# A change to a kernel

A Trainium2 kernel in raw Bass. Each change is traced through the code before it is run; then its result is given, and at the end why.

## The inputs

From the reference program:

~~~python
D_MODEL = 1024
BATCH = 1
SEQ = 256
DEPTH = 2
CHUNK = 64
Q_BLOCK = 128
NORM_EPS = 1e-6
NEG_INF = -1e30
N_EVEN = (DEPTH + 1) // 2
N_ODD = DEPTH // 2
RWKV_HEAD_DIM = 64
RWKV_WIDTH = D_MODEL // 2
RWKV_HEADS = RWKV_WIDTH // RWKV_HEAD_DIM
DECAY_LORA = 64
ICLR_LORA = 64
GATE_LORA = 160
RWKV_GN_EPS = 1e-5 * RWKV_HEAD_DIM
RWKV_SPLITS = (RWKV_WIDTH, 2 * RWKV_WIDTH, 3 * RWKV_WIDTH,
               3 * RWKV_WIDTH + DECAY_LORA, 3 * RWKV_WIDTH + DECAY_LORA + ICLR_LORA)
RWKV_COLS = 3 * RWKV_WIDTH + DECAY_LORA + ICLR_LORA + GATE_LORA
S5_WIDTH = D_MODEL - RWKV_WIDTH
S5_GROUP = 16
S5_GROUPS = S5_WIDTH // S5_GROUP
S5_STATE = 64
S5_DT_MIN = 1e-3
S5_DT_MAX = 1e-1
IN_COLS = RWKV_COLS + S5_WIDTH
MIX_WIDTH = RWKV_WIDTH + S5_WIDTH
DIFF_HEAD_DIM = 64
DIFF_V_DIM = 2 * DIFF_HEAD_DIM
DIFF_HEADS = D_MODEL // DIFF_V_DIM
DIFF_WIDTH = DIFF_HEADS * DIFF_V_DIM
MEM_LEN = 256
MEM_HEADS = 4
MEM_HEAD_DIM = D_MODEL // MEM_HEADS
D_FF = 2816
N_EXPERTS = 8
TOP_K = 2
def setup_inputs(seed=0):
    out = dict(first_inputs(seed))
    for name, value in second_inputs(seed + 1).items():
        if name != "x":
            out[name + "_2"] = value
    return out
def setup_inputs(seed=0):
    import zlib
    import numpy as np
    out = dict(_drawn_inputs(seed))
    spreads = {}
    factors = {'norm_xattn': 4.273,
     'norm_mem': 4.042,
     'xa_q_gain': 4.222,
     'xa_k_gain': 3.902,
     'rw_k_k': 8.0,
     's5_lam_re': 64.0,
     's5_b_glu': 2.932,
     'da_lam_q1': 4.105,
     'norm1_g_2': 5.443,
     'q_norm_g_2': 48.912,
     'k_norm_g_2': 44.296,
     'sg_norm_g_2': 64.0,
     'norm2_g_2': 21.605,
     'moe_b_router': 4.763,
     'sg_b_2': 8.0}
    for name, (base, spread) in spreads.items():
        noise = np.random.default_rng([zlib.crc32(name.encode()), seed]).standard_normal(out[name].shape)
        drawn = base * np.exp(spread * noise) if base else spread * noise
        out[name] = jnp.asarray(drawn.astype(out[name].dtype))
    for name, factor in factors.items():
        out[name] = (out[name] * factor).astype(out[name].dtype)
    return out
~~~

## The kernel

This version passes the check below. Parts that the changes do not touch are left out, as marked.

~~~python
import math
from contextlib import ExitStack
import numpy as np
import concourse.bass as bass
# ... lines 5 to 10 stand in the diff
D, S, M, P = 1024, 256, 256, 128
KT = D // P
CH = 256
# ... lines 14 to 18 left out
SP_ = 16
FF, FFE, NE = 2816, 3584, 8
RING, HALVES = 3, 4
# ... lines 22 to 92 left out
    at, out = 0, {}
# ... lines 94 to 98 left out
LAYER_AT, _ = offsets(LAYER_WIDTHS)
SMALL_W = LAYERS_AT + 2 * LAYER_W
def shape_constants():
# ... lines 102 to 106 left out
    row = (pos // 64).astype(f)[:, None] * inv
# ... lines 108 to 110 left out
    turn = np.zeros((P, P), f)
# ... lines 112 to 118 left out
    return {
# ... lines 120 to 125 left out
        "cos": np.cos(ang), "sin": np.sin(ang), "turn": turn,
        "dup": np.concatenate(dup, 1), "dupturn": np.concatenate([x @ turn for x in dup], 1),
# ... lines 128 to 137 stand in the diff
                  "fetch": 0, "half": 0}
        self.loops = []
        self.labels = []
    def enter(self, turn, per):
        self.loops.append((turn, per, dict(self.n)))
    def leave(self, turns):
        _, per, start = self.loops.pop()
        for k, n in self.n.items():
            assert n == start[k] + per.get(k, 0), (k, n - start[k], per)
            self.n[k] = start[k] + turns * per.get(k, 0)
    def value(self, k, offset=0, scale=1):
        v = (self.n[k] + offset) * scale
        for turn, per, _ in self.loops:
# ... lines 151 to 153 left out
    def add(self, k, by=1):
        self.n[k] += by
    def step(self, what):
        self.labels.append(what)
        self.add("meet")
        return self.value("meet", scale=3)
def build(nc, small, const, x_t, mem_t, w, out_t):
    ctx = ExitStack()
    with ctx:
        def sb(name, shape, dtype=F32):
            return ctx.enter_context(nc.sbuf_tensor(name, shape, dtype))
        def sem(name):
            return ctx.enter_context(nc.semaphore(name))
        ring = sb("ring", [P, RING, KT * 288])
        w_hi = sb("w_hi", [P, HALVES, 1024], F32R)
        w_lo = sb("w_lo", [P, HALVES, 1024], F32R)
        x_hi = sb("x_hi", [P, KT, S], F32R)
        x_lo = sb("x_lo", [P, KT, S], F32R)
        act_hi = sb("act_hi", [P, 2, 2, S], F32R)
        act_lo = sb("act_lo", [P, 2, 2, S], F32R)
        small_sb = sb("small_sb", [P, SMALL_W])
        const_sb = sb("const_sb", [P, CONST_W])
        layer_sb = sb("layer_sb", [P, LAYER_W])
        h = sb("h", [P, KT, S])
# ... lines 178 to 184 stand in the diff
            return small_sb[:, at + a:at + (width if b is None else b)]
        def lay(name, a=0, b=None):
            at, width = LAYER_AT[name]
            return layer_sb[:, at + a:at + (width if b is None else b)]
        def cst(name, a=0, b=None):
            at, width = CONST_AT[name]
            return const_sb[:, at + a:at + (width if b is None else b)]
        def slot(i, n=1):
            return arena[:, i:i + n, :].rearrange("p a b -> p (a b)")
        def tiles(ap, n=S):
            return ap.rearrange("p (t n) -> p t n", n=n)
        def flat(t):
            return t[:, :, :].rearrange("p a b -> p (a b)")
        def banks(b, n=1):
            return ps[:, b:b + n, :].rearrange("p a b -> p (a b)")
        def scalars(ap, shape):
            return ap.unsqueeze(2).to_broadcast(shape)
        def repeated(ap, shape):
            return ap.unsqueeze(1).to_broadcast(shape)
# ... lines 204 to 212 left out
        def silu_buf(f):
            return tiles(slot(5)[:, (f % 2) * 512:(f % 2) * 512 + 512])
        def gate_conv(f):
# ... lines 216 to 223 stand in the diff
        shift_tmp = tiles(slot(4, 3))
        R_, K_, V_, G_, A_, LW_, CL_, KK_ = (slot(i) for i in range(8))
# ... lines 226 to 250 left out
        loaded = sem("loaded")
        mem_loaded = sem("mem_loaded")
        arrived = [sem(f"arrived{i}") for i in range(RING)]
        hi_ready = sem("hi_ready")
        lo_ready = sem("lo_ready")
        half_used = sem("half_used")
        chunk_used = sem("chunk_used")
        evacuated = sem("evacuated")
        met = sem("met")
        passed = sem("passed")
        silu_done = sem("silu_done")
# ... lines 262 to 272 stand in the diff
            for turn, per, _ in at.loops:
                assert per.get(key, 0) % RING == 0
# ... lines 275 to 281 left out
        def stream(sp, at, src, width=CH, rows=KT):
            n = at.n["chunk"]
            s_, arr, _ = chunk_place(at)
            if n >= RING:
                sp.wait_ge(chunk_used, at.value("chunk", 1 - RING))
            dst = ring[:, s_, 0:rows * width].rearrange("p (k n) -> p k n", n=width)
            sp.dma_start(dst, src.rearrange("(k p) n -> p k n", p=P)).then_inc(arr, 16)
            at.add("chunk")
# ... lines 290 to 296 left out
        def stream_ff(sp, at, gate, up, down):
            for f in range(FF_STEPS):
                stream(sp, at, gate[:, f * CH:(f + 1) * CH])
                stream(sp, at, up[:, f * CH:(f + 1) * CH])
# ... lines 301 to 338 stand in the diff
            sp.dma_start(small_sb[:, :], small).then_inc(loaded, 16)
# ... lines 340 to 353 left out
            for l in range(2):
                stream_columns(sp, at, w["w_in_2"][l], 0, 2 * D)
                stream_columns(sp, at, w["w_out_2"][l], 0, D)
                up = w["ffn_w_up_2"][l]
# ... lines 358 to 361 left out
        mm = nc.tensor.matmul
        def next_chunk(pe, at, k_tiles=KT, width=CH):
# ... lines 364 to 366 left out
        def used(last, at):
            last.then_inc(chunk_used, 1)
            at.add("chunk")
        def next_half(pe, at, half, width=CH):
            pe.wait_ge(lo_ready, at.value("half", scale=2) + (half + 1))
            i = half_slot(at, half)
            return [w_[:, i, :].rearrange("p (k n) -> p k n", n=width) for w_ in (w_hi, w_lo)]
        def half_done(last, at, half):
            if half == 0:
                last.then_inc(half_used, 1)
# ... lines 377 to 379 left out
        def three(o, lhs, rhs, start=False, stop=False):
            mm(o, lhs[0], rhs[0], start=start, stop=False)
            mm(o, lhs[0], rhs[1], start=False, stop=False)
            return mm(o, lhs[1], rhs[0], start=False, stop=stop)
        def pe_project(pe, at, n, token=False):
            for c in range(n):
                if c >= 4:
                    pe.wait_ge(evacuated, at.value("evac", -3))
                for half in range(2):
                    ws = next_half(pe, at, half)
                    for i in range(2):
                        o = ps[:, c % 4, i * S:(i + 1) * S]
                        cs = slice(i * P, (i + 1) * P)
# ... lines 393 to 425 left out
        def pe_norm(pe, at, sq=mix, table="ones", groups=1, per=KT):
# ... lines 427 to 450 left out
        def ff_steps(eng, at, steps, per_pair, step, looped=True):
# ... lines 452 to 466 left out
        def pe_ff(pe, at, steps, looped=True):
# ... lines 468 to 481 left out
            def down(f):
                pe.wait_ge(act_ready, at.value("act", 1))
                for half in range(2):
                    ws = next_half(pe, at, half, D)
                    for o in range(KT):
                        cs = slice(o * P, (o + 1) * P)
                        last = three(banks(4, 4)[:, o * S:(o + 1) * S], (ws[0][:, 0, cs], ws[1][:, 0, cs]),
                                     (act_hi[:, f % 2, half, :], act_lo[:, f % 2, half, :]))
                    half_done(last, at, half)
                at.add("act")
            def step(f):
                gate_up(f)
                down(f - 1)
            gate_up(0)
            f = ff_steps(pe, at, steps, {"chunk": 6, "half": 6, "act": 2}, step, looped)
# ... lines 497 to 505 left out
        def pe_softmax(pe, at, units, unit=lambda u: u):
# ... lines 507 to 754 left out
        def pe_second_mixer(pe, at):
# ... lines 756 to 763 left out
            for g in range(2):
                cs = slice(g * S, (g + 1) * S)
# ... lines 766 to 772 left out
            pe.wait_ge(met, at.step("turned features, gating products"))
# ... lines 774 to 777 left out
            for qb in range(2):
# ... lines 779 to 792 left out
                pe.drain().then_inc(met, 1)
# ... lines 794 to 820 stand in the diff
            pe_project(pe, at, 6)
            pe_project_raw(pe, at, 288, 288)
# ... lines 823 to 828 left out
            pe_ff(pe, at, FF_STEPS)
            pe_norm(pe, at)
# ... lines 831 to 838 stand in the diff
                pe.wait_ge(met, at.step("the layer's small inputs"))
                pass_loop(pe, at)
# ... lines 841 to 848 left out
        def activate(o, i, func, **kw):
            return nc.scalar.activation(o, i, func, **kw)
        def copy(o, i, **kw):
            return nc.scalar.activation(o, i, ACT.Copy, **kw)
        def evac_one(eng, at, c, copy_out):
            eng.wait_ge(chunk_used, at.value("chunk", 1))
# ... lines 855 to 857 left out
        def evac_raw(act, at, copy_out):
# ... lines 859 to 861 left out
            act.wait_ge(met, at.step("projection copied out"))
            pass_loop(act, at)
        def leave_raw(dve, at):
# ... lines 865 to 867 left out
            dve.wait_ge(met, at.step("projection copied out"))
            pass_loop(dve, at)
        def split_hi(act, at, free=False):
# ... lines 871 to 879 left out
        def split_lo(dve, at):
            s_ = at.n["fetch"] % RING
            for half in range(2):
                i = half_slot(at, half)
                dve.wait_ge(hi_ready, at.value("half", scale=2) + (half + 1))
# ... lines 885 to 888 left out
        def act_project(act, at, n, copy_out=None, ahead=0):
# ... lines 890 to 900 left out
            act.wait_ge(met, at.step("projection copied out"))
            pass_loop(act, at)
        def dve_project(dve, at, n, copy_out=None, ahead=0):
# ... lines 904 to 914 left out
            dve.wait_ge(met, at.step("projection copied out"))
            pass_loop(dve, at)
        def act_root(act, o, i, scale, eps):
# ... lines 918 to 925 stand in the diff
            act.wait_ge(met, at.step("squares"))
            pass_loop(act, at)
            act.drain().then_inc(met, 1)
            act.wait_ge(met, at.step("sums of squares"))
            pass_loop(act, at)
            act_root(act, rstd[:, 0:groups * S], banks(4, 4)[:, 0:groups * S], 1.0 / dim, cst("eps"))
            if more:
                more()
            act.drain().then_inc(met, 1)
            act.wait_ge(met, at.step("roots"))
            pass_loop(act, at)
            act.drain().then_inc(met, 1)
            act.wait_ge(met, at.step("normed"))
            pass_loop(act, at)
        def act_softmax(act, at, scale, units):
# ... lines 941 to 944 left out
            act.wait_ge(met, at.step("scores less their maxima"))
# ... lines 946 to 959 left out
            act.wait_ge(met, at.step("transposes copied out"))
# ... lines 961 to 979 left out
        def act_ff(act, at, steps, convolved=False):
# ... lines 981 to 993 left out
            def step(f):
                split_hi(act, at)
                if not convolved:
                    silu(f - 1)
                split_hi(act, at)
                if convolved:
                    silu(f - 1)
                split_hi(act, at)
            f = ff_steps(act, at, steps, {"chunk": 6, "fetch": 6, "half": 6, "act": 2, "silu": 2}, step, not convolved)
# ... lines 1003 to 1152 left out
        def act_second_mixer(act, at):
# ... lines 1154 to 1164 left out
            act.wait_ge(met, at.step("turned features, gating products"))
# ... lines 1166 to 1169 left out
            for _ in range(2):
# ... lines 1171 to 1173 left out
                pass_loop(act, at)
                act.drain().then_inc(met, 1)
# ... lines 1176 to 1196 stand in the diff
            act_project(act, at, 6, lambda c, b: copy(z12[:, 2 * c:2 * c + 2, :], tiles(b)), 2)
            def lora_in(c, b):
# ... lines 1199 to 1208 left out
            act_ff(act, at, FF_STEPS)
# ... lines 1210 to 1218 stand in the diff
                act.wait_ge(met, at.step("the layer's small inputs"))
# ... lines 1220 to 1225 left out
        def tt(dve, o, a, b, op):
            nc.vector.tensor_tensor(o, a, b, op)
            dve.drain()
        def ts(dve, o, a, s1, s2=None, op0=ALU.mult, op1=None):
            nc.vector.tensor_scalar(o, a, s1, s2, op0, *([op1] if op1 is not None else []))
            dve.drain()
        def stt(dve, o, a, s, b, op0, op1):
            nc.vector.scalar_tensor_tensor(o, a, s, b, op0, op1)
            dve.drain()
        MUL, ADD, SUB = ALU.mult, ALU.add, ALU.subtract
        def split_x(dve):
# ... lines 1237 to 1243 stand in the diff
            nc.vector.tensor_tensor(sq[:, 0:n, :], src[:, 0:n, :], src[:, 0:n, :], MUL)
            if before:
                before()
# ... lines 1247 to 1258 stand in the diff
            pass_loop(dve, at)
            for t in range(n):
# ... lines 1261 to 1267 stand in the diff
                after()
# ... lines 1269 to 1271 left out
        def dve_residual(dve, at, n=4, ahead=0):
            dve_project(dve, at, n, ahead=ahead, copy_out=lambda c, b: nc.vector.tensor_tensor(h[:, 2 * c:2 * c + 2, :], tiles(b),
                                                                  h[:, 2 * c:2 * c + 2, :], ADD))
        def dve_softmax(dve, at, biased=None, lam=None):
# ... lines 1276 to 1286 left out
            dve.wait_ge(met, at.step("scores less their maxima"))
# ... lines 1288 to 1295 left out
            if lam is not None:
                second = total.rearrange("p (a c b) -> p a c b", c=2, b=2)[:, :, 1, :]
# ... lines 1298 to 1339 left out
        def dve_step(dve, at, f, gate=None, taps=None):
            split_lo(dve, at)
            if taps:
                dve_act(dve, at, f - 1, gate, taps, lambda: split_lo(dve, at))
            else:
                dve_act(dve, at, f - 1, gate)
                split_lo(dve, at)
            split_lo(dve, at)
        def dve_act(dve, at, f, gate=None, taps=None, between=None):
# ... lines 1349 to 1370 left out
        def dve_ff_end(dve, at, f, gate=None, taps=None):
            dve_act(dve, at, f, gate, taps)
            split_lo(dve, at)
            at.add("chunk")
            dve.drain().then_inc(met, 1)
            dve.wait_ge(met, at.step("down products"))
            pass_loop(dve, at)
            nc.vector.tensor_tensor(flat(h), banks(4, 4), flat(h), ADD)
            dve.drain().then_inc(met, 1)
            dve.wait_ge(met, at.step("residual"))
            pass_loop(dve, at)
# ... lines 1382 to 1641 left out
        def dve_second_mixer(dve, at):
# ... lines 1643 to 1651 left out
            dve_norm(dve, at, qk, qk, lambda t: lay("gq") if t < 4 else lay("gk"), 5, 1,
                     before=gating_squares, after=gating_normed)
            dve.drain().then_inc(met, 1)
            dve.wait_ge(met, at.step("turned features, gating products"))
# ... lines 1656 to 1674 left out
            for qb in range(2):
# ... lines 1676 to 1682 left out
                    split_x(dve)
                dve.drain().then_inc(met, 1)
# ... lines 1685 to 1731 stand in the diff
            dve_project(dve, at, 6, ahead=2)
# ... lines 1733 to 1739 left out
            f = ff_steps(dve, at, FF_STEPS, {"chunk": 6, "fetch": 6, "half": 6, "act": 2, "silu": 2},
                         lambda f: dve_step(dve, at, f))
            dve_ff_end(dve, at, f)
# ... lines 1743 to 1761 stand in the diff
                dve.drain().then_inc(met, 1)
                dve.wait_ge(met, at.step("the layer's small inputs"))
# ... lines 1764 to 1775 left out
        places = [Place(), Place(), Place()]
# ... lines 1777 to 1788 left out
        for other in places[1:]:
            for n, (a, b) in enumerate(zip(places[0].labels, other.labels)):
# ... lines 1791 to 1798 stand in the diff
    names = list(WIDTHS) + [f"{n}_{l}" for l in range(2) for n in LAYER_WIDTHS]
# ... lines 1800 to 1802 left out
    arrays = {
        "small": np.ascontiguousarray(np.concatenate([packed[n] for n in names], 1)),
        "const": np.concatenate([np.asarray(v, np.float32) for v in shape_constants().values()], 1),
# ... lines 1806 to 1811 stand in the diff
def kernel(**inputs):
# ... lines 1813 to 1821 left out
~~~

## The check

Each version is built for the chip and then run in the instruction-level simulator with its race detector on. The run must end, and the outputs must be finite and agree with the reference within bounds. A version can fail by a data race, a semaphore race, a deadlock, NaN or inf, wrong values, a read of memory that it has not written, or a refusal by the build. The simulator fills memory that was never written with NaN and refuses most reads of bytes that still belong to an earlier tile.

## Change 1, to the kernel above

~~~diff
--- before.py
+++ after.py
@@ -5,6 +5,7 @@
 from concourse import mybir
 F32 = mybir.dt.float32
 F32R = mybir.dt.float32r
+I32 = mybir.dt.int32
 ALU = mybir.AluOpType
 ACT = mybir.ActivationFunctionType
 AX = mybir.AxisListType.X
@@ -128,10 +129,38 @@
         "dist": np.abs(q - k).reshape(P, 2 * S),
         "hidden": np.where(k // 64 <= q // 64, 0.0, -BIG).reshape(P, 2 * S),
         "rev": np.broadcast_to(NE - np.arange(NE), (P, NE)),
+        "earlier": p[:, None] < p[None, :], "places": np.broadcast_to(np.arange(P), (P, P)),
+        "number": np.broadcast_to(np.arange(NE), (P, NE)),
         "eps": np.full((P, 1), 1e-6), "gn_eps": np.full((P, 1), 1e-5 * 64),
     }
 CONST_AT, CONST_W = offsets({n: v.shape[1] for n, v in shape_constants().items()})
-FF_STEPS, MOE_STEPS = FF // CH, NE * FFE // CH
+FF_STEPS = FF // CH
+EXTRA = 3
+SLOTS = NE + EXTRA
+WIDE = 512
+PER_SLOT = FFE // WIDE
+TURNS = SLOTS * PER_SLOT
+PIECES = 6 * TURNS
+RAWS, SPLITS = 4, 4
+def first_piece(g):
+    return 6 * g - 2 if g else 0
+def down_piece(g):
+    return 6 * g + 8 if g < TURNS - 1 else PIECES - 2
+def side_order():
+    out = [("turn", 0, 0), ("gather", 0, 0), ("gather", 0, 1)]
+    for s in range(SLOTS):
+        if s + 1 < SLOTS:
+            out += [("turn", s + 1, 0), ("gather", s + 1, 0), ("gather", s + 1, 1)]
+        if s:
+            out += [("scatter", s - 1, part) for part in range(4)]
+    return out + [("scatter", SLOTS - 1, part) for part in range(4)]
+SIDE_AT = {which: n + 1 for n, which in enumerate(side_order())}
+def expert_pieces(gate, up, down):
+    def columns(m):
+        return m.reshape(NE, 2, 4, P, PER_SLOT, WIDE).transpose(0, 4, 1, 3, 2, 5)
+    rows = down.reshape(NE, PER_SLOT, 2, 2, P, D).transpose(0, 1, 2, 4, 3, 5)
+    parts = [m.reshape(NE, PER_SLOT, 2, P, 2048) for m in (columns(gate), columns(up), rows)]
+    return np.concatenate(parts, 2).reshape(NE * 6 * PER_SLOT * P, 2048)
 class Place:
     def __init__(self):
         self.n = {"meet": 0, "chunk": 0, "evac": 0, "act": 0, "silu": 0, "conv": 0,
@@ -178,7 +207,21 @@
         mix = sb("mix", [P, KT, S])
         rstd = sb("rstd", [P, 2048])
         tiny = sb("tiny", [P, 272])
+        arena_at = nc.sbuf_base
         arena = sb("arena", [P, 18, 1024])
+        def over(name, at, shape, dtype=F32):
+            return nc.alloc_sbuf_tensor_at(name, shape, dtype, offset=arena_at + at)
+        more_hi = over("more_hi", 0, [P, 2, 2048], F32R)
+        more_lo = over("more_lo", 16384, [P, 2, 2048], F32R)
+        more_raw = over("more_raw", 32768, [P, 2048])
+        y_hi = over("y_hi", 40960, [P, D], F32R)
+        y_lo = over("y_lo", 45056, [P, D], F32R)
+        sel = over("sel", 49152, [P, 2, 2, P])
+        sel_t = over("sel_t", 51200, [P, 3, S], F32R)
+        prod = over("prod", 54272, [P, 2, WIDE])
+        silu = over("silu", 58368, [P, 2, WIDE])
+        route = over("route", 62464, [P, 256])
+        extra_expert = over("extra_expert", 63488, [P, 8], I32)
         ps = ctx.enter_context(nc.psum_tensor("ps", [P, 8, 512], F32))
         def sm(name, a=0, b=None):
             at, width = SMALL_AT[name]
@@ -216,8 +259,18 @@
             return tiles(slot(6)[:, (f % 2) * 512:(f % 2) * 512 + 512])
         def up_conv(f):
             return tiles(slot(7)[:, (f % 2) * 512:(f % 2) * 512 + 512])
-        gate_rep = slot(6, 2).rearrange("p (b e n) -> p b e n", b=2, n=P)
-        gate_bc = tiles(slot(8, 2))
+        x_tok = rstd[:, :].rearrange("p (b n) -> p b n", b=2)
+        rank_col = route[:, 0:2 * SLOTS].rearrange("p (b s) -> p b s", b=2)
+        gate_col = route[:, 32:32 + 2 * SLOTS].rearrange("p (b s) -> p b s", b=2)
+        gate_row = route[:, 64:67]
+        def raw_piece(n):
+            r = n % RAWS
+            return ring[:, r, 0:2048] if r < RING else more_raw[:, :]
+        def split_piece(n):
+            b = n % SPLITS
+            if b < 2:
+                return [t[:, 2 * b:2 * b + 2, :].rearrange("p a n -> p (a n)") for t in (w_hi, w_lo)]
+            return [t[:, b - 2, :] for t in (more_hi, more_lo)]
         def by64(ap):
             return ap.rearrange("p (j n) -> p j n", n=C)
         z12, zg = tiles(slot(0, 3)), tiles(slot(3)[:, 0:3 * S])
@@ -262,11 +315,28 @@
         conv_done = sem("conv_done")
         act_ready = sem("act_ready")
         result_ready = sem("result_ready")
+        arena_free = sem("arena_free")
+        slots_known = sem("slots_known")
+        piece_arrived = [sem(f"piece_arrived{i}") for i in range(RAWS)]
+        piece_hi = sem("piece_hi")
+        piece_lo = sem("piece_lo")
+        piece_used = sem("piece_used")
+        gate_silu = sem("gate_silu")
+        prod_done = sem("prod_done")
+        turned = sem("turned")
+        turned_hi = sem("turned_hi")
+        turned_lo = sem("turned_lo")
+        y_high = sem("y_high")
+        y_out = sem("y_out")
+        sel_built = sem("sel_built")
+        side_done = sem("side_done")
+        side_high = sem("side_high")
+        side_free = sem("side_free")
         stored = sem("stored")
         def pass_loop(eng, at):
             if at.loops:
                 eng.sem_inc(passed, 1)
-        SECOND = 14 + 16 + 3 * FF_STEPS + 16 + 16 + 3 * MOE_STEPS
+        SECOND = 14 + 16 + 3 * FF_STEPS + 16 + 16
         def chunk_place(at, key="chunk"):
             n = at.n[key]
             value = 16 * (n // RING + 1)
@@ -301,38 +371,34 @@
                 if f:
                     stream(sp, at, down[(f - 1) * CH:f * CH, :], D, 2)
             stream(sp, at, down[(FF_STEPS - 1) * CH:FF_STEPS * CH, :], D, 2)
-        EXPERT_PAIRS = FFE // CH // 2
-        def expert_loops(eng, at, per_pair, body, last=EXPERT_PAIRS):
-            parts = ((0, 1, 1, EXPERT_PAIRS), (1, NE - 1, 0, EXPERT_PAIRS), (NE - 1, NE, 0, last))
-            for e0, e1, j0, j1 in parts:
-                n = j1 - j0
-                with eng.Fori(e0, e1) as e:
-                    turn = e - e0 if e0 else e
-                    at.enter(turn, {k: n * v for k, v in per_pair.items()})
-                    with eng.Fori(j0, j1) as j:
-                        at.enter(j - j0 if j0 else j, per_pair)
-                        body(e, j)
-                        at.leave(n)
-                    at.leave(e1 - e0)
         def stream_moe(sp, at):
-            gate, up = w["moe_w_gate"][0], w["moe_w_up"][0]
-            down = w["moe_w_down"][0].rearrange("e f d -> (e f) d")
-            def gate_up(e, f):
-                for m in (gate, up):
-                    src = m[bass.ds(e, 1), :, bass.ds(f * CH, CH)]
-                    stream(sp, at, src.rearrange("e k n -> (e k) n"))
-            def down_rows(row):
-                stream(sp, at, down[bass.ds(row, CH), :], D, 2)
-            def pair(e, j):
-                gate_up(e, j * 2)
-                down_rows(e * FFE + j * (2 * CH) + -CH)
-                gate_up(e, j * 2 + 1)
-                down_rows(e * FFE + j * (2 * CH))
-            gate_up(0, 0)
-            gate_up(0, 1)
-            down_rows(0)
-            expert_loops(sp, at, {"chunk": 6}, pair)
-            down_rows(NE * FFE - CH)
+            moe = w["moe"].rearrange("(e c p) n -> e c p n", c=6 * PER_SLOT, p=P)
+            known = None
+            def piece(n, g, part):
+                e, f = divmod(g, PER_SLOT)
+                r = n % RAWS
+                if n >= RAWS:
+                    sp.wait_ge(piece_lo, n - RAWS + 1)
+                if n == RING:
+                    sp.wait_ge(arena_free, 1)
+                c = 6 * f + part
+                src = moe[e, c, :, :] if e < NE else moe[bass.ds(known[e - NE], 1), c, :, :].rearrange(
+                    "e p n -> (e p) n")
+                sp.dma_start(raw_piece(n), src).then_inc(piece_arrived[r], 16)
+            sp.wait_ge(chunk_used, at.n["chunk"])
+            for g in range(TURNS):
+                if g == NE * PER_SLOT:
+                    sp.wait_ge(slots_known, 1)
+                    known = [sp.value_load(extra_expert[0:1, i:i + 1], min_val=0, max_val=NE - 1)
+                             for i in range(EXTRA)]
+                for part in range(4):
+                    piece(first_piece(g) + part, g, part)
+                if g:
+                    for part in range(2):
+                        piece(down_piece(g - 1) + part, g - 1, 4 + part)
+            for part in range(2):
+                piece(down_piece(TURNS - 1) + part, TURNS - 1, 4 + part)
+            sp.wait_ge(piece_lo, PIECES)
         def sync_program(sp):
             at = Place()
             sp.dma_start(const_sb[:, :], const).then_inc(loaded, 16)
@@ -794,27 +860,127 @@
                 pe.wait_ge(met, at.step("attention output"))
                 pass_loop(pe, at)
             pe_project(pe, at, 4)
-        def pe_moe_gates(pe, at):
+        def pe_moe(pe, at):
+            pe.sem_inc(arena_free, 1)
             for b in range(2):
                 for k in range(KT):
                     mm(ps[:, 0, b * NE:(b + 1) * NE], mix[:, k, b * P:(b + 1) * P],
                        sm("w_router", k * NE, (k + 1) * NE), start=k == 0, stop=k == KT - 1)
-            pe.drain().then_inc(met, 1)
-            pe.wait_ge(met, at.step("logits"))
+            for b in range(2):
+                for k in range(KT):
+                    nc.tensor.transpose(banks(4 + 2 * b, 2)[:, k * P:(k + 1) * P], mix[:, k, b * P:(b + 1) * P],
+                                        cst("ident"))
+            pe.drain().then_inc(met, 1)
+            pe.wait_ge(met, at.step("logits, x token-major"))
             pe.drain().then_inc(met, 1)
             pe.wait_ge(met, at.step("the two largest logits"))
-            pe.drain().then_inc(met, 1)
-            pe.wait_ge(met, at.step("exponential of their difference"))
-            pe.drain().then_inc(met, 1)
-            pe.wait_ge(met, at.step("gates by token"))
-            for e in range(NE):
+            chosen = route[:, 96:112].rearrange("p (b e) -> p b e", b=2)
+            mm(ps[:, 0, 0:NE], cst("earlier"), chosen[:, 0, :], start=True, stop=True)
+            mm(ps[:, 0, NE:2 * NE], cst("earlier"), chosen[:, 1, :], start=True, stop=False)
+            mm(ps[:, 0, NE:2 * NE], cst("ones"), chosen[:, 0, :], start=False, stop=True)
+            mm(ps[:, 0, 2 * NE:3 * NE], cst("ones"), chosen[:, 0, :], start=True, stop=False)
+            mm(ps[:, 0, 2 * NE:3 * NE], cst("ones"), chosen[:, 1, :], start=False, stop=True)
+            pe.drain().then_inc(met, 1)
+            pe.wait_ge(met, at.step("exponential of their difference, ranks"))
+            def side_bank(*which):
+                n = SIDE_AT[which]
+                if n > 1:
+                    pe.wait_ge(side_free, n - 1)
+            def turn_selection(s):
+                side_bank("turn", s, 0)
+                pe.wait_ge(sel_built, s + 1)
                 for b in range(2):
-                    mm(banks(0, 4)[:, e * S + b * P:e * S + (b + 1) * P], gate_rep[:, b, e, :], cst("ident"),
-                       start=True, stop=True)
-            pe.drain().then_inc(met, 1)
-            pe.wait_ge(met, at.step("gates on every partition"))
-            pe.drain().then_inc(met, 1)
-            pe.wait_ge(met, at.step("gates copied out"))
+                    nc.tensor.transpose(ps[:, 7, b * P:(b + 1) * P], sel[:, s % 2, b, :], cst("ident"))
+                for b in range(2):
+                    last = mm(ps[:, 7, S:S + 1], sel[:, s % 2, b, :], gate_col[:, b, s:s + 1],
+                              start=b == 0, stop=b == 1)
+                last.then_inc(side_done, 1)
+            def gather(s, half):
+                side_bank("gather", s, half)
+                for k in range(4):
+                    for b in range(2):
+                        last = mm(ps[:, 7, k * P:(k + 1) * P],
+                                  x_tok[:, b, (4 * half + k) * P:(4 * half + k + 1) * P], sel[:, s % 2, b, :],
+                                  start=b == 0, stop=b == 1)
+                last.then_inc(side_done, 1)
+            def scatter(s, part):
+                side_bank("scatter", s, part)
+                pe.wait_ge(y_out, s + 1)
+                for t in range(2):
+                    cs = slice((2 * part + t) * P, (2 * part + t + 1) * P)
+                    o = ps[:, 7, t * S:(t + 1) * S]
+                    mm(o, y_hi[:, cs], sel_t[:, s % 3, :], start=True, stop=False)
+                    last = mm(o, y_lo[:, cs], sel_t[:, s % 3, :], start=False, stop=True)
+                last.then_inc(side_done, 1)
+            def columns(g, bank, n):
+                s = g // PER_SLOT
+                xs = slice((s % 2) * P, (s % 2) * P + P)
+                for part in range(2):
+                    pe.wait_ge(piece_lo, n + part + 1)
+                    hi, lo = (t.rearrange("p (k n) -> p k n", n=WIDE) for t in split_piece(n + part))
+                    for k in range(4):
+                        xk = 4 * part + k
+                        last = three(ps[:, bank, :], (x_hi[:, xk, xs], x_lo[:, xk, xs]), (hi[:, k, :], lo[:, k, :]),
+                                     xk == 0, xk == KT - 1)
+                    last.then_inc(piece_used, 1)
+            def gate(g):
+                if g > 1:
+                    pe.wait_ge(gate_silu, g - 1)
+                if g % PER_SLOT == 0:
+                    pe.wait_ge(side_free, SIDE_AT["gather", g // PER_SLOT, 1])
+                columns(g, g % 2, first_piece(g))
+            def up(g):
+                if g > 1:
+                    pe.wait_ge(prod_done, g - 1)
+                columns(g, 2 + g % 2, first_piece(g) + 2)
+            def turn(g):
+                pe.wait_ge(prod_done, g + 1)
+                if g:
+                    pe.wait_ge(turned_lo, g)
+                for q in range(4):
+                    last = nc.tensor.transpose(ps[:, 6, q * P:(q + 1) * P], prod[:, g % 2, q * P:(q + 1) * P],
+                                               cst("ident"))
+                last.then_inc(turned, 1)
+            def down(g):
+                s, f = divmod(g, PER_SLOT)
+                if f == 0 and s:
+                    pe.wait_ge(y_out, s)
+                pe.wait_ge(turned_lo, g + 1)
+                for part in range(2):
+                    n = down_piece(g) + part
+                    pe.wait_ge(piece_lo, n + 1)
+                    hi, lo = (t.rearrange("p (q n) -> p q n", n=D) for t in split_piece(n))
+                    for q in range(2):
+                        cs = slice(q * P, (q + 1) * P)
+                        for d in range(2):
+                            ds = slice(d * WIDE, (d + 1) * WIDE)
+                            last = three(ps[:, 4 + d, :], (act_hi[:, g % 2, part, cs], act_lo[:, g % 2, part, cs]),
+                                         (hi[:, q, ds], lo[:, q, ds]),
+                                         f == 0 and part == 0 and q == 0, f == PER_SLOT - 1 and part == 1 and q == 1)
+                    last.then_inc(piece_used, 1)
+            turn_selection(0)
+            for half in range(2):
+                gather(0, half)
+            for g in range(TURNS):
+                s, f = divmod(g, PER_SLOT)
+                gate(g)
+                if g:
+                    turn(g - 1)
+                up(g)
+                if g:
+                    down(g - 1)
+                if f == 0 and s + 1 < SLOTS:
+                    turn_selection(s + 1)
+                if f in (1, 2) and s + 1 < SLOTS:
+                    gather(s + 1, f - 1)
+                if f >= 3 and s:
+                    scatter(s - 1, f - 3)
+            turn(TURNS - 1)
+            down(TURNS - 1)
+            for part in range(4):
+                scatter(SLOTS - 1, part)
+            pe.drain().then_inc(met, 1)
+            pe.wait_ge(met, at.step("the experts' sum"))
         def tensor_program(pe, at):
             pe.wait_ge(loaded, 48)
             pe_norm(pe, at)
@@ -831,8 +997,7 @@
             pe_diff(pe, at)
             pe_memory(pe, at)
             pe_norm(pe, at)
-            pe_moe_gates(pe, at)
-            pe_ff(pe, at, MOE_STEPS)
+            pe_moe(pe, at)
             with pe.Fori(0, 2) as layer:
                 at.enter(layer, PER_LAYER)
                 pe.drain().then_inc(met, 1)
@@ -918,8 +1083,8 @@
             activate(o, i, ACT.Ln, scale=scale, bias=eps)
             act.drain()
             activate(o, o, ACT.Exp, scale=-0.5)
-        def act_norm(act, at, dim=D, groups=1, more=None, into_x=None):
-            if dim == D if into_x is None else into_x:
+        def act_norm(act, at, dim=D, groups=1, more=None, into_x=None, ahead=True):
+            if ahead and (dim == D if into_x is None else into_x):
                 split_hi(act, at, True)
                 split_hi(act, at, True)
             act.drain().then_inc(met, 1)
@@ -1176,21 +1341,66 @@
                 act.wait_ge(met, at.step("attention output"))
                 pass_loop(act, at)
             act_project(act, at, 4)
-        def act_moe_gates(act, at):
-            act.drain().then_inc(met, 1)
-            act.wait_ge(met, at.step("logits"))
+        def act_moe(act, at):
+            def high(n):
+                act.wait_ge(piece_arrived[n % RAWS], 16 * (n // RAWS + 1))
+                if n >= SPLITS:
+                    act.wait_ge(piece_used, n - SPLITS + 1)
+                copy(split_piece(n)[0], raw_piece(n)).then_inc(piece_hi, 1)
+            def side(which, s, part):
+                act.wait_ge(side_done, SIDE_AT[which, s, part])
+                if which == "turn":
+                    copy(sel_t[:, s % 3, :], ps[:, 7, 0:S])
+                    copy(gate_row[:, s % 3:s % 3 + 1], ps[:, 7, S:S + 1]).then_inc(side_free, 1)
+                if which == "gather":
+                    copy(x_hi[:, 4 * part:4 * part + 4, (s % 2) * P:(s % 2) * P + P],
+                         tiles(ps[:, 7, :], P)).then_inc(side_high, 1)
+            def gate_to_silu(g):
+                act.wait_ge(piece_used, first_piece(g) + 2)
+                if g > 1:
+                    act.wait_ge(prod_done, g - 1)
+                activate(silu[:, g % 2, :], ps[:, g % 2, :], ACT.Silu).then_inc(gate_silu, 1)
+            def turned_high(g):
+                act.wait_ge(turned, g + 1)
+                copy(act_hi[:, g % 2, :, :], tiles(ps[:, 6, :])).then_inc(turned_hi, 1)
+            def y_to_high(s):
+                act.wait_ge(piece_used, down_piece(PER_SLOT * s + PER_SLOT - 1) + 2)
+                if s:
+                    act.wait_ge(side_done, SIDE_AT["scatter", s - 1, 3])
+                copy(y_hi[:, :], banks(4, 2), scale=gate_row[:, s % 3:s % 3 + 1]).then_inc(y_high, 1)
+            high(0)
+            high(1)
+            act.drain().then_inc(met, 1)
+            act.wait_ge(met, at.step("logits, x token-major"))
+            copy(rstd[:, :], banks(4, 4))
             act.drain().then_inc(met, 1)
             act.wait_ge(met, at.step("the two largest logits"))
             activate(tiny[:, 100:102], tiny[:, 100:102], ACT.Exp)
             act.drain().then_inc(met, 1)
-            act.wait_ge(met, at.step("exponential of their difference"))
-            act.drain().then_inc(met, 1)
-            act.wait_ge(met, at.step("gates by token"))
-            act.drain().then_inc(met, 1)
-            act.wait_ge(met, at.step("gates on every partition"))
-            copy(slot(8, 2), banks(0, 4))
-            act.drain().then_inc(met, 1)
-            act.wait_ge(met, at.step("gates copied out"))
+            act.wait_ge(met, at.step("exponential of their difference, ranks"))
+            high(2)
+            side("turn", 0, 0)
+            side("gather", 0, 0)
+            side("gather", 0, 1)
+            for g in range(TURNS):
+                s, f = divmod(g, PER_SLOT)
+                if f == 1 and s + 1 < SLOTS:
+                    side("turn", s + 1, 0)
+                if f in (2, 3) and s + 1 < SLOTS:
+                    side("gather", s + 1, f - 2)
+                if f == 1 and s:
+                    y_to_high(s - 1)
+                n, end = first_piece(g) + 3, min(first_piece(g + 1) + 3, PIECES) if g + 1 < TURNS else PIECES
+                for i in range(n, end):
+                    high(i)
+                    if i == n + 1:
+                        if g:
+                            turned_high(g - 1)
+                        gate_to_silu(g)
+            turned_high(TURNS - 1)
+            y_to_high(SLOTS - 1)
+            act.drain().then_inc(met, 1)
+            act.wait_ge(met, at.step("the experts' sum"))
         def scalar_program(act, at):
             act.wait_ge(loaded, 48)
             act_norm(act, at)
@@ -1210,9 +1420,8 @@
             act_norm(act, at)
             act_diff(act, at)
             act_memory(act, at)
-            act_norm(act, at)
-            act_moe_gates(act, at)
-            act_ff(act, at, MOE_STEPS)
+            act_norm(act, at, ahead=False)
+            act_moe(act, at)
             with act.Fori(0, 2) as layer:
                 at.enter(layer, PER_LAYER_SILU)
                 act.drain().then_inc(met, 1)
@@ -1237,7 +1446,7 @@
             nc.vector.tensor_copy(x_hi[:, :, :], mix[:, :, :])
             dve.drain()
             nc.vector.tensor_tensor(x_lo[:, :, :], mix[:, :, :], x_hi[:, :, :], SUB)
-        def dve_norm(dve, at, src, dst, gain, groups=1, per=KT, sq=mix, before=None, after=None):
+        def dve_norm(dve, at, src, dst, gain, groups=1, per=KT, sq=mix, before=None, after=None, ahead=True):
             x = dst is None
             dst = mix if x else dst
             n = groups * per
@@ -1247,12 +1456,12 @@
             dve.drain().then_inc(met, 1)
             dve.wait_ge(met, at.step("squares"))
             pass_loop(dve, at)
-            if x:
+            if x and ahead:
                 split_lo(dve, at)
             dve.drain().then_inc(met, 1)
             dve.wait_ge(met, at.step("sums of squares"))
             pass_loop(dve, at)
-            if x:
+            if x and ahead:
                 split_lo(dve, at)
             dve.drain().then_inc(met, 1)
             dve.wait_ge(met, at.step("roots"))
@@ -1261,7 +1470,7 @@
                 g = t // per
                 nc.vector.scalar_tensor_tensor(dst[:, t, :], src[:, t, :], gain(t), rstd[:, g * S:(g + 1) * S],
                                                MUL, MUL)
-            if x:
+            if x and ahead:
                 dve.drain()
                 split_x(dve)
             if after:
@@ -1685,47 +1894,138 @@
                 dve.wait_ge(met, at.step("attention output"))
                 pass_loop(dve, at)
             dve_residual(dve, at)
-        def dve_moe_gates(dve, at):
+        def dve_moe(dve, at):
             shape = [P, 2, NE]
             def area(i):
                 return tiles(tiny[:, 128 + 16 * i:144 + 16 * i], NE)
-            logit, chosen, first, second = area(0), area(1), area(2), area(3)
+            def by_block(ap):
+                return ap.rearrange("p (b e) -> p b e", b=2)
+            logit, worth, first, second = area(0), area(1), area(2), area(3)
             top, mark = tiny[:, 96:98], tiny[:, 98:100]
             diff, p1, p2 = tiny[:, 100:102], tiny[:, 102:104], tiny[:, 104:106]
+            chosen, rank, place = (by_block(route[:, 96 + 16 * i:112 + 16 * i]) for i in range(3))
+            over_full, count = route[:, 144:152], route[:, 152:160]
+            taken = route[:, 160:160 + EXTRA * NE].rearrange("p (i e) -> p i e", i=EXTRA)
+            number = route[:, 184:184 + EXTRA]
+            picked = by_block(route[:, 192:208])
+            def low(n):
+                dve.wait_ge(piece_hi, n + 1)
+                hi, lo = split_piece(n)
+                nc.vector.tensor_tensor(lo, raw_piece(n), hi, SUB).then_inc(piece_lo, 1)
             def take_largest(o, largest):
                 nc.vector.reduce_max(largest, logit, AX)
                 dve.drain()
-                tt(dve, chosen, logit, scalars(largest, shape), ALU.is_ge)
-                tt(dve, chosen, chosen, repeated(cst("rev"), shape), MUL)
-                nc.vector.reduce_max(mark, chosen, AX)
+                tt(dve, worth, logit, scalars(largest, shape), ALU.is_ge)
+                tt(dve, worth, worth, repeated(cst("rev"), shape), MUL)
+                nc.vector.reduce_max(mark, worth, AX)
                 dve.drain()
-                tt(dve, o, chosen, scalars(mark, shape), ALU.is_ge)
-            dve.drain().then_inc(met, 1)
-            dve.wait_ge(met, at.step("logits"))
+                tt(dve, o, worth, scalars(mark, shape), ALU.is_ge)
+            def build_selection(s):
+                if s > 1:
+                    dve.wait_ge(side_done, SIDE_AT["gather", s - 2, 1])
+                nc.vector.tensor_scalar(sel[:, s % 2, 0, :], cst("places"), rank_col[:, 0, s:s + 1], None, ALU.is_equal)
+                nc.vector.tensor_scalar(sel[:, s % 2, 1, :], cst("places"), rank_col[:, 1, s:s + 1], None,
+                                        ALU.is_equal).then_inc(sel_built, 1)
+            def side(which, s, part):
+                if which == "gather":
+                    dve.wait_ge(side_high, 2 * s + part + 1)
+                    xs = slice((s % 2) * P, (s % 2) * P + P)
+                    nc.vector.tensor_tensor(x_lo[:, 4 * part:4 * part + 4, xs], tiles(ps[:, 7, :], P),
+                                            x_hi[:, 4 * part:4 * part + 4, xs], SUB).then_inc(side_free, 1)
+                if which == "scatter":
+                    dve.wait_ge(side_done, SIDE_AT[which, s, part])
+                    nc.vector.tensor_tensor(h[:, 2 * part:2 * part + 2, :], tiles(ps[:, 7, :]),
+                                            h[:, 2 * part:2 * part + 2, :], ADD).then_inc(side_free, 1)
+            def product(g):
+                dve.wait_ge(piece_used, first_piece(g) + 4)
+                dve.wait_ge(gate_silu, g + 1)
+                if g > 1:
+                    dve.wait_ge(turned, g - 1)
+                nc.vector.tensor_tensor(prod[:, g % 2, :], silu[:, g % 2, :], ps[:, 2 + g % 2, :],
+                                        MUL).then_inc(prod_done, 1)
+            def turned_low(g):
+                dve.wait_ge(turned_hi, g + 1)
+                nc.vector.tensor_tensor(act_lo[:, g % 2, :, :], tiles(ps[:, 6, :]), act_hi[:, g % 2, :, :],
+                                        SUB).then_inc(turned_lo, 1)
+            def y_to_low(s):
+                dve.wait_ge(y_high, s + 1)
+                nc.vector.scalar_tensor_tensor(y_lo[:, :], banks(4, 2), gate_row[:, s % 3:s % 3 + 1], y_hi[:, :],
+                                               MUL, SUB).then_inc(y_out, 1)
+            nc.vector.memset(route[:, :], 0.0)
+            low(0)
+            dve.drain().then_inc(met, 1)
+            dve.wait_ge(met, at.step("logits, x token-major"))
             tt(dve, logit, tiles(ps[:, 0, 0:2 * NE], NE), repeated(sm("b_router"), shape), ADD)
             take_largest(first, top)
             stt(dve, logit, first, -BIG, logit, MUL, ADD)
             take_largest(second, diff)
             tt(dve, diff, diff, top, SUB)
+            tt(dve, chosen, first, second, ADD)
             dve.drain().then_inc(met, 1)
             dve.wait_ge(met, at.step("the two largest logits"))
-            dve.drain().then_inc(met, 1)
-            dve.wait_ge(met, at.step("exponential of their difference"))
+            low(1)
+            dve.drain().then_inc(met, 1)
+            dve.wait_ge(met, at.step("exponential of their difference, ranks"))
+            ts(dve, rank, tiles(ps[:, 0, 0:2 * NE], NE), 1.0, None, ADD)
+            tt(dve, place, rank, chosen, MUL)
+            ts(dve, rank_col[:, :, 0:NE], place, -1.0, None, ADD)
             ts(dve, p1, diff, 1.0, None, ADD)
             nc.vector.reciprocal(p1, p1)
             dve.drain()
             tt(dve, p2, p1, diff, MUL)
             tt(dve, first, first, scalars(p1, shape), MUL)
             tt(dve, second, second, scalars(p2, shape), MUL)
-            tt(dve, first, first, second, ADD)
-            flat16 = tiny[:, 160:176]
-            nc.vector.tensor_copy(slot(6, 2).rearrange("p (b n) -> p b n", n=P), scalars(flat16, [P, 16, P]))
-            dve.drain().then_inc(met, 1)
-            dve.wait_ge(met, at.step("gates by token"))
-            dve.drain().then_inc(met, 1)
-            dve.wait_ge(met, at.step("gates on every partition"))
-            dve.drain().then_inc(met, 1)
-            dve.wait_ge(met, at.step("gates copied out"))
+            tt(dve, gate_col[:, :, 0:NE], first, second, ADD)
+            build_selection(0)
+            build_selection(1)
+            stt(dve, place, chosen, -float(P), place, MUL, ADD)
+            ts(dve, over_full, ps[:, 0, 2 * NE:3 * NE], float(P), None, ALU.is_gt)
+            nc.vector.tensor_tensor_scan(count, cst("ones", 0, NE), over_full, 0.0, MUL, ADD)
+            dve.drain()
+            for i in range(EXTRA):
+                ts(dve, taken[:, i, :], count, float(i + 1), None, ALU.is_equal)
+            tt(dve, taken, taken, repeated(over_full, [P, EXTRA, NE]), MUL)
+            for i in range(EXTRA):
+                mine = repeated(taken[:, i, :], shape)
+                tt(dve, picked, place, mine, MUL)
+                nc.vector.reduce_sum(rank_col[:, :, NE + i], picked, AX)
+                dve.drain()
+                tt(dve, picked, gate_col[:, :, 0:NE], mine, MUL)
+                nc.vector.reduce_sum(gate_col[:, :, NE + i], picked, AX)
+                dve.drain()
+            ts(dve, rank_col[:, :, NE:SLOTS], rank_col[:, :, NE:SLOTS], -1.0, None, ADD)
+            tt(dve, taken, taken, repeated(cst("number"), [P, EXTRA, NE]), MUL)
+            nc.vector.reduce_sum(number, taken, AX)
+            dve.drain()
+            nc.vector.tensor_copy(extra_expert[:, 0:EXTRA], number).then_inc(slots_known, 1)
+            side("gather", 0, 0)
+            side("gather", 0, 1)
+            for g in range(TURNS):
+                s, f = divmod(g, PER_SLOT)
+                if f in (2, 3) and s + 1 < SLOTS:
+                    side("gather", s + 1, f - 2)
+                if f >= 4 and s:
+                    side("scatter", s - 1, f - 4)
+                if f == 0 and s > 1:
+                    side("scatter", s - 2, 3)
+                if f == 1 and s:
+                    y_to_low(s - 1)
+                if f == 4 and s + 2 < SLOTS:
+                    build_selection(s + 2)
+                n, end = first_piece(g) + 2, min(first_piece(g + 1) + 2, PIECES) if g + 1 < TURNS else PIECES
+                for i in range(n, end):
+                    low(i)
+                    if i == n + 1 and g:
+                        turned_low(g - 1)
+                    if i == n + 3:
+                        product(g)
+            turned_low(TURNS - 1)
+            side("scatter", SLOTS - 2, 3)
+            y_to_low(SLOTS - 1)
+            for part in range(4):
+                side("scatter", SLOTS - 1, part)
+            dve.drain().then_inc(met, 1)
+            dve.wait_ge(met, at.step("the experts' sum"))
         def vector_program(dve, at):
             dve.wait_ge(loaded, 48)
             dve_norm(dve, at, h, None, lambda t: sm("g_mix", t, t + 1))
@@ -1743,19 +2043,8 @@
             dve_norm(dve, at, h, None, lambda t: sm("g_mix", KT + t, KT + t + 1))
             dve_diff(dve, at)
             dve_memory(dve, at, 1)
-            dve_norm(dve, at, h, None, lambda t: sm("g_ffn", KT + t, KT + t + 1))
-            dve_moe_gates(dve, at)
-            def gates(e):
-                return gate_bc[:, bass.ds(e, 1), :].to_broadcast([P, 2, S])
-            def expert_pair(e, j):
-                dve_step(dve, at, 3, gates(e))
-                dve_step(dve, at, 4, gates(e))
-            dve_step(dve, at, 1, gates(0))
-            dve_step(dve, at, 2, gates(0))
-            expert_loops(dve, at, {"chunk": 6, "fetch": 6, "half": 6, "act": 2, "silu": 2}, expert_pair,
-                         EXPERT_PAIRS - 1)
-            dve_step(dve, at, 5, gates(NE - 1))
-            dve_ff_end(dve, at, 5, gates(NE - 1))
+            dve_norm(dve, at, h, None, lambda t: sm("g_ffn", KT + t, KT + t + 1), ahead=False)
+            dve_moe(dve, at)
             with dve.Fori(0, 2) as layer:
                 at.enter(layer, PER_LAYER_SILU)
                 nc.vector.tensor_copy(layer_sb[:, :], small_sb[:, bass.ds(layer * LAYER_W + LAYERS_AT, LAYER_W)])
@@ -1791,8 +2080,7 @@
                 assert a == b, (n, a, b)
             assert len(places[0].labels) == len(other.labels)
 WEIGHTS = ["hy_w_in", "s5_w_glu", "hy_w_out", "xa_w_q", "xa_w_kv", "xa_w_o", "ff_w_gate", "ff_w_up",
-           "ff_w_down", "da_w_qkv", "da_w_o", "moe_w_gate", "moe_w_up", "moe_w_down", "w_in_2",
-           "w_out_2", "ffn_w_up_2", "ffn_w_down_2"]
+           "ff_w_down", "da_w_qkv", "da_w_o", "moe", "w_in_2", "w_out_2", "ffn_w_up_2", "ffn_w_down_2"]
 def launch_arrays(inputs):
     i = {k: np.asarray(v) for k, v in inputs.items()}
     packed = small_inputs(i)
@@ -1806,6 +2094,7 @@
         "x_t": np.ascontiguousarray(i["x"][0].T),
         "mem_t": np.ascontiguousarray(i["mem"][0].T),
     }
+    i["moe"] = expert_pieces(i["moe_w_gate"][0], i["moe_w_up"][0], i["moe_w_down"][0])
     for n in WEIGHTS:
         arrays[n] = np.ascontiguousarray(i[n])
     return arrays
~~~

### Trace

1. Hunks in order.
   - `I32` and the constants `earlier`, `places`, `number` (264 more columns, 1056 bytes).
   - `SLOTS` = 11, `PER_SLOT` = 7, `TURNS` = 77, `PIECES` = 462; the piece and side orders; `expert_pieces`.
   - Eleven tensors laid over `arena`; `x_tok` over `rstd`; `raw_piece`, `split_piece`.
   - Seventeen semaphore names (20 semaphores); `SECOND` without the MoE term.
   - `stream_moe` with a run-time expert number; `pe_moe`, `act_moe`, `dve_moe`.
   - `ahead=False` in the norm before them; the host array `moe`.

2. Overlay. `more_hi` ends at 16384, `more_lo` 32768, `more_raw` 40960, `y_hi` 45056, `y_lo` 49152, `sel` 51200, `sel_t` 54272, `prod` 58368, `silu` 62464, `route` 63488, `extra_expert` 63520. The arena has 18·4096 = 73728 bytes, so nothing overlaps or runs out. `arena_at = nc.sbuf_base` is taken just before the arena; `tiny` is 1088 bytes, a multiple of 32. Whether the allocator accepts the overlay is not shown. `SMALL_W` and `CONST_W` are left out, so no total can be formed.

3. Host layout. `columns` gives (8, 7, 2, 128, 4, 512): piece row p holds k = 0..3 of 512 columns, which `"p (k n)"` undoes with `xk = 4 * part + k`. `down` gives (8, 7, 2, 128, 2, 1024), matching `"p (q n)"`. The index `c = 6 * f + part` matches the concatenation.

4. Piece order. `first_piece` is 0, 4, 10, ..., 454; `down_piece(0)` = 8, `down_piece(1)` = 14, `down_piece(75)` = 458, `down_piece(76)` = 460. SP sends 0-3, 4-7, 8-9, 10-13, 14-15 and so on. PE uses gate(1), up(1), down(0): 4-5, 6-7, 8-9. Thus `piece_used` counts in piece order.

5. Raw and split slots. Can a DMA overwrite a raw piece still read? Piece n waits `piece_lo` ≥ n-3, so the subtraction of n-4 is done, and the ACT copy before it through `piece_hi`. Each `piece_arrived[r]` therefore has one DMA in flight, as the Trainium skill asks of DMA semaphores. Raw 3 lies in the arena and waits `arena_free`, raised after "normed". Raws 0-2 wait for every earlier chunk. `high(n)` waits `piece_used` ≥ n-3 before reusing a split slot; slots 0 and 1 are first written after the norm's meetings.

6. Startup trips. ACT does high 0, 1, 2 around the meetings, then turn and gathers of slot 0. DVE does low 0, 1, routing, then the gathers. PE's gate(0) waits `side_free` ≥ 3. Does gate(0) overwrite bank 0 while DVE reads counts there? `ts(dve, over_full, ps[:, 0, 2 * NE:3 * NE]...)` precedes both `side("gather", 0, ...)` on DVE, and the third increment is the latter's. Closed.

7. First turns for deadlock. At g=0 ACT does high 3, 4, silu(0), then 5, 6; high(4) needs `piece_used` 1, which gate(0) gives from low 0. DVE does low 2-5, then product(0), needing `piece_used` 4: lows 2 and 3 are behind it. At g=1 ACT does 7, 8, turned_high(0), silu(1), 9-12; high(8) needs piece 4 used, whose low is done. DVE does low 6, 7, turned_low(0), 8, 9, product(1), 10, 11; product(1) needs `piece_used` 8, so lows 6 and 7. high(12) needs 9 used, so down(0) part 0, which needs `turned_lo` 1 and low 8. All flow.

8. A slot boundary, g = 7s+1. `y_to_high(s - 1)` waits `piece_used` for down(g-2), that is 6g-2 = `first_piece(g)`. DVE finished lows up to `first_piece(g)+1` at g-1, so PE can reach it. Then `y_to_low` raises `y_out`, and PE's down(g-1), which starts the next sum in banks 4-5, waits `y_out` ≥ s. No cycle, and the sum is not overwritten early.

9. Side order. PE: turn(s+1) at f=0, gathers at 1 and 2, scatters at 3-6; the list has the same order. ACT takes turn at f=1, gathers at 2, 3. DVE takes gathers at 2, 3, scatter parts 0-2 at 4-6, part 3 at the next f=0. For s=10 no turn or gather exists; scatter(9,3) is taken after the loop, before `y_to_low(10)`. Is `side_free`, raised by ACT and DVE, ambiguous? Increment n follows `side_done` n, which PE raises only after `side_free` n-1, so one value has one producer.

10. Last trip. At g=76 DVE does low 456-461, turned_low(75) after 457, product(76) after 459. ACT does 457-461. Then turn(76), turned_high, turned_low, down(76), `piece_used` 462, y_to_high(10), `y_out` 11, four scatters. Ends.

11. Reuse. `sel_t` and `gate_row` have three places: turn(s+1) replaces s-2, whose scatter precedes in side order. `sel[s%2]` waits for gather(s-2,1). The `x_hi` half of s-1 is rewritten only after gather(s+1), later on PE than all of slot s-1's gate and up matmuls; the Trainium skill says matmuls complete in program order. `prod`, `silu`, `act_hi`, bank 6 and banks 0-3 each wait on the reader two turns earlier, or one for bank 6.

12. PSUM. Several `start` groups share banks 0 and 7, but each finishes before the next starts; the skill on PSUM says the first matmul clears bits, not data, so the transposed columns survive the gate column. Down sums in banks 4 and 5 share with no other group. ACT and DVE reads of banks 4-7 are chained by `y_high`, `turned_hi`, `side_high`.

13. Routing. `earlier` as lhsT gives the count of k < m. Chosen tokens get rank, others -1. Over-full experts (more than 128 of 512 choices) number at most three. `place - 128*chosen` gives extra ranks 1..128 before the final minus one; unused slots get -1 and gate 0, expert 0. Views in `route` (0-22, 32-54, 64-67, 96-208) are disjoint. DVE steps are drained between dependent operations. At turn 0 PE reads `gate_col` columns 0 and 11 while DVE writes columns 8+i and 19+i: distinct bytes.

14. SP reads `extra_expert` only after `slots_known`, raised by the copy that writes it. The scale operand of `copy(y_hi...)` is a `[P, 1]` pointer, which ScalarE takes. Each VectorE operation has at most one PSUM tensor.

15. Aftermath. Removed chunks were 3·112 = 336, a multiple of 3 and 4, so slot phases stay. With `ahead=False` neither ACT nor DVE splits a chunk in that norm, so counters agree. Meeting labels are four in each program. SP waits `piece_lo` 462 before reusing the ring. The definition of `p` in `shape_constants` is left out.

16. Weighing: no printed line fails. The riskiest access is gate(0)'s write of bank 0 against the routing counts, closed by `pe.wait_ge(side_free, SIDE_AT["gather", g // PER_SLOT, 1])`. Remaining doubt is space and the overlay allocator. The forecast is a pass.

Verdict before the run: it passes the check (chance of passing: 79 in 100).

### Result

The version passed the check. It also gave the right result on a Trainium2 chip.

## Why change 1 passed

A near version failed with a data race:

~~~text
RaceCondition: Single-core race (core 0)
WRITE(route_58) without proper synchronization with prior op READ(route_58) which is PE instruction #5953, but this WRITE is only synchronized with PE instructions through #5950.
Prior Instruction I-7205 :  PE Matmult out=[dt.float32@ps_set+3840:[[4096, 128], [1, 1]]] in=[dt.float32@route_58_set+32:[[256, 128], [1, 1]], dt.float32@sel_54_set:[[512, 128], [1, 128]]] start_tensor_calc=True stop_tensor_calc=False tile_size=(128, 128) tile_position=(0, 0) 
[cut]
~~~

From that version to this one:

~~~diff
--- before.py
+++ after.py
@@ -1970,6 +1970,4 @@
             tt(dve, place, rank, chosen, MUL)
             ts(dve, rank_col[:, :, 0:NE], place, -1.0, None, ADD)
-            build_selection(0)
-            build_selection(1)
             ts(dve, p1, diff, 1.0, None, ADD)
             nc.vector.reciprocal(p1, p1)
@@ -1979,4 +1977,6 @@
             tt(dve, second, second, scalars(p2, shape), MUL)
             tt(dve, gate_col[:, :, 0:NE], first, second, ADD)
+            build_selection(0)
+            build_selection(1)
             stt(dve, place, chosen, -float(P), place, MUL, ADD)
             ts(dve, over_full, ps[:, 0, 2 * NE:3 * NE], float(P), None, ALU.is_gt)
~~~

The easiest place to break is the read of `gate_col` in `turn_selection`. For slot 0, PE waits only `pe.wait_ge(sel_built, s + 1)` and then multiplies `sel` by `gate_col[:, b, s:s + 1]`. So `sel_built` must vouch for the gates as well as for `sel`. In this version `tt(dve, gate_col[:, :, 0:NE], first, second, ADD)`, which drains, precedes `build_selection(0)`, so the increment follows the gate write.

In the near version both `build_selection` calls stood before that write. PE could pass the wait and read gates that DVE had yet to write. The message fits. Its matmul writes `ps` at 3840, which is 7·512 + 256, bank 7 column `S`, and reads `route` at 32, the first element of `gate_col`. The writing instruction is not named; it is likely this `tt`, the one later write that covers element 32.

The rule comes from the code and the message: a semaphore does not cover what its engine does after the increment. Later DVE writes to `gate_col` hit elements 40-42 and 51-53, while PE's reads for slots 0 and 1 hit 32, 33, 43 and 44.

The trace in hindsight. Recounting the offsets, piece numbers, waits and PSUM banks gives the trace's values. Step 13 came nearest to the real risk: it set PE's read of `gate_col` columns 0 and 11 against the writes of columns 8+i and 19+i. It did not state that the write of columns 0 to 7 precedes the `sel_built` increment, the point on which the near version broke, and the last step named bank 0 instead. The doubt about space and the overlay allocator, which rested on left-out lines, is settled by the pass.

To carry over. When one semaphore releases a consumer that reads two buffers, check that the producer has written both before the increment, here `gate_col` as well as `sel` before `sel_built`.
